# Transformer layer with two FFNs, latent attention and a state-space branch

A Trainium2 kernel in Tile, and a series of changes to it. Each change is traced through the code, then its result is given.

The kernel runs one layer over 1024 tokens: a feed-forward block, a branch of latent attention beside a state-space scan with gates, a second feed-forward block and a gated projection, with residuals and layer norms between them. Most matrix products split each float32 operand into a high and a low `F32R` part on the Scalar and Vector engines, and the PE sums three products in PSUM. The feed-forward blocks use a seven-product block scheme whose operand differences the Vector engine forms, `ffn_down` forming its own in place. PSUM is shared between two two-bank `up` tiles and four one-bank `dn` tiles, and large operands rotate through tagged SBUF slots. The order of engines and DMAs comes from the recorded reads and writes of each tile, with `tc.issue_after` adding queue order in a few places.

## The inputs

The reference program's inputs, by name, type and shape:

~~~text
x: float32 [1, 1024, 1024]
p: float32 [1, 1, 1024, 256]
ffn1_w1: float32 [1, 1024, 2816]
ffn1_w3: float32 [1, 1024, 2816]
ffn1_w2: float32 [1, 2816, 1024]
ln1_g: float32 [1, 1024]
ln1_b: float32 [1, 1024]
w_in: float32 [1, 1024, 3232]
q_norm_g: float32 [1, 384]
kv_norm_g: float32 [1, 256]
w_uq: float32 [1, 384, 8, 96]
w_uk: float32 [1, 256, 8, 64]
w_uv: float32 [1, 256, 8, 64]
w_o_attn: float32 [1, 512, 1024]
ssm_lam_re_f: float32 [1, 32, 64]
ssm_lam_im_f: float32 [1, 32, 64]
ssm_log_dt_f: float32 [1, 32]
ssm_b_re_f: float32 [1, 32, 64, 16]
ssm_b_im_f: float32 [1, 32, 64, 16]
ssm_c_re_f: float32 [1, 32, 16, 64]
ssm_c_im_f: float32 [1, 32, 16, 64]
ssm_lam_re_b: float32 [1, 32, 64]
ssm_lam_im_b: float32 [1, 32, 64]
ssm_log_dt_b: float32 [1, 32]
ssm_b_re_b: float32 [1, 32, 64, 16]
ssm_b_im_b: float32 [1, 32, 64, 16]
ssm_c_re_b: float32 [1, 32, 16, 64]
ssm_c_im_b: float32 [1, 32, 16, 64]
ssm_d: float32 [1, 32, 16]
w_glu: float32 [1, 512, 512]
w_o_ssm: float32 [1, 512, 1024]
w_out: float32 [1, 1024, 1024]
ln2_g: float32 [1, 1024]
ln2_b: float32 [1, 1024]
ffn2_w1: float32 [1, 1024, 2816]
ffn2_w3: float32 [1, 1024, 2816]
ffn2_w2: float32 [1, 2816, 1024]
ln3_g: float32 [1, 1024]
ln3_b: float32 [1, 1024]
ple_w_proj: float32 [1, 256, 1024]
ple_w_gate: float32 [1, 1024, 1024]
ln4_g: float32 [1, 1024]
ln4_b: float32 [1, 1024]
~~~

## The kernel

This version passes the check below. Parts that the changes do not touch are left out, as marked.

~~~python
from contextlib import ExitStack
from itertools import chain
import concourse.bass as bass
from concourse import mybir
from concourse.masks import make_identity
from concourse._compat import with_exitstack
F32 = mybir.dt.float32
F32R = mybir.dt.float32r
BF16 = mybir.dt.bfloat16
I32 = mybir.dt.int32
AF = mybir.ActivationFunctionType
ALU = mybir.AluOpType
AX = mybir.AxisListType
PSUM = bass.MemoryType.PSUM
DRAM = bass.MemoryType.DRAM
ALPHA = 2.0 ** 0.25
LN_EPS = 1e-5
RMS_EPS = 1e-6
D = 1024
NF = 22
HEADS = 8
SCALE = 96.0 ** -0.5
CH = 3
HB = 3
RAW = 4
NP = NF // 2
DUOS = [(p, min(2, NP - p)) for p in range(0, NP, 2)]
@with_exitstack
def layer_kernel(ctx, tc, A):
    nc = tc.nc
    enter = ctx.enter_context
    V, S, G, PE = nc.vector, nc.scalar, nc.gpsimd, nc.tensor
    cst = enter(tc.tile_pool(name="cst", bufs=1))
    wts = enter(tc.tile_pool(name="wts", bufs=3))
    xts = enter(tc.tile_pool(name="xts", bufs=4))
    sml = enter(tc.tile_pool(name="sml", bufs=4))
    dram = enter(tc.tile_pool(name="dram", bufs=1, space=DRAM))
    pup = enter(tc.tile_pool(name="pup", bufs=2, space=PSUM))
    pdn = enter(tc.tile_pool(name="pdn", bufs=4, space=PSUM))
    idt = cst.tile([128, 128], F32, name="idt")
    make_identity(nc, idt)
    def split(src, hi, lo):
        a = S.activation(hi, src, AF.Copy)
        return a, V.tensor_tensor(out=lo, in0=src, in1=hi.bitcast(F32), op=ALU.subtract)
    def load_raw(src, n=1024, note=None):
        raw = wts.tile([128, n], F32, tag="raw", bufs=RAW, name="raw")
        dma = nc.sync.dma_start(raw, src)
        if note is not None:
            note.append(dma)
        return raw
    def wload(src, tag="u", pool=None, bufs=None, n=1024):
        pool = pool or wts
        raw = load_raw(src, n)
        hi = pool.tile([128, n], F32R, tag=tag if tag == "v" else tag + "h", bufs=bufs, name="whi")
        lo = pool.tile([128, n], F32R, tag=tag if tag == "v" else tag + "l", bufs=bufs, name="wlo")
        split(raw, hi, lo)
        return hi, lo
    def mm3(out, pairs):
        n, last = 0, 3 * len(pairs) - 1
        for (ah, al), (bh, bl) in pairs:
            for a, b in ((ah, bh), (ah, bl), (al, bh)):
                PE.matmul(out, lhsT=a, rhs=b, start=(n == 0), stop=(n == last))
                n += 1
    def xtiles():
        hi = [xts.tile([128, 8, 512], F32R, tag="x", name="xhi") for _ in range(2)]
        lo = [xts.tile([128, 8, 512], F32R, tag="x", name="xlo") for _ in range(2)]
        return hi, lo
    def up(ps, w, xT, h):
        wh, wl = w
        mm3(ps, [((wh[:, k * 128:k * 128 + 128], wl[:, k * 128:k * 128 + 128]),
                  (xT[0][h][:, k, :], xT[1][h][:, k, :])) for k in range(8)])
    def up_pair(ps, ws, xT, h):
        for k in range(8):
            ks = slice(k * 128, k * 128 + 128)
            for p, (wh, wl) in zip(ps, ws):
                for i, (a, b) in enumerate(((wh, xT[0]), (wh, xT[1]), (wl, xT[0]))):
                    PE.matmul(p, lhsT=a[:, ks], rhs=b[h][:, k, :],
                              start=(k == 0 and i == 0), stop=(k == 7 and i == 2))
    def ln_params(t, g, b):
        for i, src in enumerate((g, b)):
            nc.sync.dma_start(t[:, i, :], src.to_broadcast([128, D]))
        return t[:, 0, :], t[:, 1, :]
    def layer_norm(a, sums, gt, bt, pool, out=None):
        nm, sq, v, y, rs = [sml.tile([128, 1], F32, tag=f"ln{i}", name=f"ln{i}") for i in range(5)]
        V.tensor_scalar(out=nm, in0=sums[:, 0:1], scalar1=sums[:, 1:2], scalar2=-1.0 / D,
                        op0=ALU.add, op1=ALU.mult)
        scratch = pool.tile([128, 1024], BF16, tag="s", bufs=2, name="scr")
        S.activation(scratch, a, AF.Square, bias=nm, accum_out=sq)
        V.tensor_scalar(out=v, in0=sq, scalar1=1.0 / D, scalar2=LN_EPS, op0=ALU.mult, op1=ALU.add)
        S.activation(sq, v, AF.Sqrt)
        V.reciprocal(y, sq)
        V.tensor_tensor(out=sq, in0=y, in1=y, op=ALU.mult)
        V.tensor_tensor(out=sq, in0=sq, in1=v, op=ALU.mult)
        V.tensor_scalar(out=sq, in0=sq, scalar1=-0.5, scalar2=1.5, op0=ALU.mult, op1=ALU.add)
        V.tensor_tensor(out=rs, in0=y, in1=sq, op=ALU.mult)
        cs = [slice(0, 1024)] if out is None else [slice(c, c + 512) for c in (0, 512)]
        for c in cs:
            V.scalar_tensor_tensor(out=a[:, c], in0=a[:, c], scalar=nm, in1=gt[:, c], op0=ALU.add, op1=ALU.mult)
        for c in cs:
            V.scalar_tensor_tensor(out=a[:, c], in0=a[:, c], scalar=rs, in1=bt[:, c], op0=ALU.mult, op1=ALU.add)
            if out is not None:
                nc.sync.dma_start(out[:, c], a[:, c])
    def transpose_in(a, j, xT, late):
        hi, lo = xT
        h, c = divmod(j, 4)
        cs = slice(c * 128, c * 128 + 128)
        n = 4 if late else 8
        for k0 in range(0, 8, n):
            t = (pdn if late else pup).tile([128, n * 128], F32, tag="dn" if late else "up", name="tln")
            for k in range(n):
                PE.transpose(t[:, k * 128:k * 128 + 128], a[:, (k0 + k) * 128:(k0 + k) * 128 + 128], idt)
            split(t.rearrange("p (k n) -> p k n", k=n), hi[h][:, k0:k0 + n, cs], lo[h][:, k0:k0 + n, cs])
    def blocks_of(xa, tb, tc_, td):
        a, b = slice(0, 4), slice(4, 8)
        return {1: [t[:, a, :] for t in xa], 2: [t[:, b, :] for t in xa],
                6: [t[:, a, :] for t in tb], 5: [t[:, b, :] for t in tb],
                7: [t[:, a, :] for t in tc_], 3: [t[:, b, :] for t in tc_],
                4: [td[:, a, :], td[:, b, :]]}
    def turned(srcs):
        t = pup.tile([128, 512 * len(srcs)], F32, tag="up", name="tln")
        for i, src in enumerate(srcs):
            for k in range(4):
                PE.transpose(t[:, i * 512 + k * 128:i * 512 + k * 128 + 128], src[:, k * 128:k * 128 + 128], idt)
        return t.rearrange("p (k n) -> p k n", n=128)
    def transpose_blocks(a, j, X):
# ... lines 126 to 132 left out
        split(t[:, 4:8, :], tc_[0][:, 4:8, cs], tc_[1][:, 4:8, cs])
    def differences(b11, b21, b12, b22):
        V.tensor_tensor(out=b22, in0=b22, in1=b12, op=ALU.subtract)
        V.tensor_tensor(out=b12, in0=b12, in1=b11, op=ALU.subtract)
        V.tensor_tensor(out=b11, in0=b22, in1=b11, op=ALU.add)
        V.tensor_tensor(out=b21, in0=b21, in1=b11, op=ALU.subtract)
    behind_splits = []
    def norm_in(steps, acc, gt, bt, xT, pool, done=None, lag=3, blocks=False):
        ready = []
        def bring(late):
            j = ready.pop(0)
            if blocks:
                transpose_blocks(acc, j, xT)
            else:
                transpose_in(acc[j], j, xT, late)
            if done:
                done(j)
        def finish(n=8):
            while ready and n:
                bring(True)
                n -= 1
        for j, sums in steps:
            with ExitStack() as after:
                for i in behind_splits:
                    after.enter_context(tc.issue_after(i.ins))
                layer_norm(acc[j], sums, gt, bt, pool)
            ready.append(j)
            if len(ready) > lag and ready[0] < 4:
                bring(False)
        return finish
    def down(acc, hs, ws, first, last):
        for j in range(8):
            sums = sml.tile([128, 2], F32, tag="sums", bufs=8, name="sums")
            for n in range(2):
                js, ns = slice(j * 128, j * 128 + 128), slice(n * 512, n * 512 + 512)
                p = pdn.tile([128, 512], F32, tag="dn", name="pd")
                mm3(p, [((h[0][:, js], h[1][:, js]), (w[0][:, ns], w[1][:, ns]))
                        for h, w in zip(hs, ws)])
                a = acc[j][:, ns]
                if first or last:
                    V.scalar_tensor_tensor(out=a, in0=a, scalar=ALPHA if first else 1.0, in1=p,
                                           op0=ALU.mult, op1=ALU.add,
                                           accum_out=sums[:, n:n + 1] if last else None)
                else:
                    V.tensor_tensor(out=a, in0=a, in1=p, op=ALU.add)
            yield j, sums
    def prod(out, a, b, first):
        n = 0
        for k in range(4):
            ks = slice(k * 128, k * 128 + 128)
            for x, y in ((a[0], b[0]), (a[0], b[1]), (a[1], b[0])):
                PE.matmul(out, lhsT=x[:, ks], rhs=y[:, k, :], start=(first and n == 0), stop=(n == 11),
                          skip_group_check=True)
                n += 1
    def slabs_in(src, p):
        return load_raw(src[p]), load_raw(src[p + NP])
    def sums_of(fp, r1, r2, hl=None):
        l, r = slice(0, 512), slice(512, 1024)
        if hl is None:
            hl = [wts.tile([128, 1024], F32R, tag=t, name=n) for t, n in (("uh", "whi"), ("ul", "wlo"))]
            split(r1, *hl)
        c = fp.tile([128, 1024], F32, tag="v", bufs=4, name="c")
        V.tensor_tensor(out=c[:, r], in0=r2[:, l], in1=r2[:, r], op=ALU.add)
        V.tensor_tensor(out=c[:, l], in0=c[:, r], in1=r1[:, l], op=ALU.subtract)
        sh, sl = [wts.tile([128, 1024], F32R, tag=t, name=n) for t, n in (("uh", "shi"), ("ul", "slo"))]
        split(c, sh, sl)
        V.tensor_tensor(out=r2[:, l], in0=r1[:, l], in1=r2[:, l], op=ALU.subtract)
        th, tl = [fp.tile([128, 1024], F32R, tag="v", bufs=4, name=n) for n in ("thi", "tlo")]
        split(r2, th, tl)
        V.tensor_tensor(out=r1[:, l], in0=r1[:, r], in1=c[:, l], op=ALU.subtract)
        f = fp.tile([128, 1024], F32R, tag="v", bufs=4, name="fhl")
# ... lines 204 to 207 left out
    def plain(B, ws, half, row, s):
        u, g = [pdn.tile([128, 512], F32, tag="dn", name=n) for n in ("pu", "pg")]
# ... lines 210 to 220 left out
    def ffn_up(fp, X, w1, w3, hd, first):
        l, r = slice(0, 512), slice(512, 1024)
        def big(name):
            return fp.tile([128, 1024], F32, tag="a", bufs=8, name=name)
        def product(A, B, left, right, d21, begun):
            x, z = begun
            y = pup.tile([128, 512], F32, tag="up", name="py")
# ... lines 228 to 239 left out
        def banks():
            return [pdn.tile([128, 512], F32, tag="dn", name=n) for n in ("px", "pz")]
        def start(A, B):
            x, z = banks()
            prod(x, A[1], B[1], True)
            prod(z, A[2], B[2], True)
            return x, z
        def finish(p, s1, s2):
            c1, c2 = big("c1"), big("c2")
            V.tensor_tensor(out=c1[:, l], in0=s1[:, r], in1=s2[:, r], op=ALU.add)
            V.tensor_tensor(out=c1[:, r], in0=c1[:, l], in1=s1[:, l], op=ALU.subtract)
            V.tensor_tensor(out=c2[:, l], in0=s1[:, l], in1=s1[:, r], op=ALU.subtract)
            V.tensor_tensor(out=c2[:, r], in0=s2[:, l], in1=c1[:, r], op=ALU.subtract)
            for i, t in ((1, s1[:, l]), (2, s2[:, l]), (4, s2[:, r]), (5, c1[:, l]), (6, c1[:, r]),
                         (7, c2[:, l]), (3, c2[:, r])):
                nc.sync.dma_start(hd[i - 1][p // 2][:, p % 2, :], t)
# ... lines 256 to 268 left out
            def times(x):
                V.scalar_tensor_tensor(out=s2[:, l], in0=s2[:, l], scalar=0.5, in1=x, op0=ALU.mult, op1=ALU.mult)
# ... lines 271 to 275 left out
    def ffn_down(fp, acc, x0, hd, w2, homes, hs):
        W, ends = {}, {}
        sums = [sml.tile([128, 2], F32, tag="sums", bufs=8, name="sums") for _ in range(8)]
        def block(i, q):
            p, n = DUOS[q]
            t, o = (W[i], p) if p < 8 else (ends[i[0]], 3 * i[1] + p - 8)
            return t[:, o:o + n, :]
        def fetch(i):
            if i[0] not in ends:
                ends[i[0]] = homes["end", i[0]]("w2e", F32)
            W[i] = homes[i]("w2w", F32)
            for q in range(len(DUOS)):
                p, n = DUOS[q]
                behind(lambda: nc.sync.dma_start(block(i, q), w2[i[0], i[1]][:, p:p + n, :]))
        def behind(load):
            if hs:
                with tc.issue_after(hs[-1].ins):
                    load()
            else:
                load()
        X = [pdn.tile([128, 512], F32, tag="dn", name="pd") for _ in range(4)]
        follows = {1: 5, 5: 6, 6: 3, 3: 7, 7: 2, 2: 4}
        ahead = None
        def hload(i, q):
            n = DUOS[q][1] * 512
            return load_raw(hd[i - 1][q].rearrange("p a b -> p (a b)")[:, 0:n], n, hs)
        def add(out, j, n, ps, first, last):
            a = acc[j][:, n * 512:n * 512 + 512]
            if first or last:
                V.scalar_tensor_tensor(out=a, in0=a, scalar=ALPHA if first else 1.0, in1=ps, op0=ALU.mult, op1=ALU.add,
                                       accum_out=sums[j][:, n:n + 1] if last else None)
            else:
                V.tensor_tensor(out=a, in0=a, in1=ps, op=ALU.add)
        b11, b12, b21, b22 = (0, 0), (0, 1), (1, 0), (1, 1)
        stages = ((1, 0, True, [(0, 0, True, False)]), (5, 1, True, [(4, 1, True, False)]),
                  (6, 0, False, [(0, 1, True, False)]), (3, 1, False, [(0, 1, False, True)]),
                  (7, 0, False, [(4, 1, False, True)]), (2, 1, True, [(0, 0, False, True)]),
                  (4, 0, False, [(4, 0, True, True)]))
        want = {1: b11, 5: b12, 6: b22, 2: b21}
        right = {1: b11, 5: b11, 6: b11, 3: b22, 7: b12, 2: b21, 4: b11}
        less = {5: (b12, b11), 6: (b22, b11), 7: (b22, b12), 4: (b21, b11)}
        for i, bank, fresh, reads in stages:
            if i == 1:
                fetch(want[i])
            if bank == 1 and fresh:
                yy = [pup.tile([128, 1024], F32, tag="up", name="pdy") for _ in range(2)]
                Y = [t[:, c:c + 512] for t in yy for c in (0, 512)]
            P = Y if bank else X
            held = []
            for q, (p, n) in enumerate(DUOS):
                if q == 0:
                    h = ahead or hload(i, 0)
                else:
                    h = hload(i, q)
                if q == len(DUOS) - 1 and i != 4:
                    ahead = hload(follows[i], 0)
                if q == 2 and i != 4 and follows[i] in want:
                    fetch(want[follows[i]])
                if q == 4 and i in (1, 5):
                    for j in range(4):
                        behind(lambda: nc.sync.dma_start(acc[j + (i == 5) * 4], x0[j + (i == 5) * 4]))
                w = block(right[i], q)
                if i in less:
                    x, y = (block(b, q) for b in less[i])
                    V.tensor_tensor(out=w, in0=x, in1=y, op=ALU.subtract)
                hh, hl = [wts.tile([128, 1024], F32R, tag=t, name=o) for t, o in (("uh", "hh"), ("ul", "hl"))]
                wh, wl = [fp.tile([128, 1024], F32R, tag="v", bufs=4, name=o) for o in ("wh", "wl")]
                split(h[:, 0:n * 512], hh[:, 0:n * 512], hl[:, 0:n * 512])
                last = split(w, *[t[:, 0:n * 512].rearrange("p (a b) -> p a b", a=n) for t in (wh, wl)])
                held.append((p, n, hh, hl, wh, wl))
                if i == 4 and 0 < q < 5:
                    behind_splits[:] = last
                    yield q - 1, sums[q - 1]
                    behind_splits.clear()
                if i == 4 and q == 4:
                    continue
                def part(t, first_p=held[0][0]):
                    for p, n, hh, hl, wh, wl in held:
                        for a in range(n):
                            ts = slice(a * 512 + t * 128, a * 512 + t * 128 + 128)
                            ws = slice(a * 512, a * 512 + 512)
                            for m, (x, y) in enumerate(((hh, wh), (hh, wl), (hl, wh))):
                                PE.matmul(P[t], lhsT=x[:, ts], rhs=y[:, ws], start=(fresh and p + a == 0 and m == 0),
                                          stop=(p + a == NP - 1 and m == 2), skip_group_check=True)
                for t in range(4):
                    part(t)
                    if q == len(DUOS) - 1:
                        for j, nn, first, last in reads:
                            add(None, j + t, nn, P[t], first, last)
                        if i == 4:
                            yield 4 + t, sums[4 + t]
                held = []
    def tok(t):
        return t.rearrange("(p j) d -> j p d", j=8)
    gad = dram.tile([8, 128, 1024], F32, name="gad")
    gbd = dram.tile([8, 128, 1024], F32, name="gbd")
    mbd = dram.tile([8, 128, 1024], F32, name="mbd")
    latd = dram.tile([6, 128, 1024], F32, name="latd")
    rmsd = dram.tile([2, 1, 1024], F32, name="rmsd")
    ud = dram.tile([4, 128, 1024], F32, name="ud")
    zd = dram.tile([4, 128, 1024], F32, name="zd")
    def half(state, h):
        for w, p in zip(*state):
            up(p[:, h * 512:h * 512 + 512], w, x1T, h)
    def begin(jobs):
        state = ([wload(A[src][m]) for src, m, _, _ in jobs],
                 [pup.tile([128, 1024], F32, tag="up", name="pg") for _ in jobs])
        half(state, 0)
        return state
    def project(ev, jobs, state=None):
        state = state or begin(jobs)
        half(state, 1)
        for (_, m, func, dst), p in zip(jobs, state[1]):
            o = ev.tile([128, 1024], F32, tag="ev", bufs=2, name="og")
            S.activation(o, p, func)
            nc.sync.dma_start(dst[m], o)
        return o
    gates = ([("w_gb", m, AF.Sigmoid, gbd) for m in range(8)]
             + [("w_ga", m, AF.Sigmoid, gad) for m in range(8)])
    x1d = dram.tile([8, 128, 1024], F32, name="x1d")
    def xx(name, dt=F32R, shape=(128, 8, 512)):
        return xts.tile(list(shape), dt, tag="x", name=name)
    hd = dram.tile([7, 6, 128, 2, 512], F32, name="hd")
    with tc.tile_pool(name="f1", bufs=1, reuse_waits="tile") as fp:
        def fx(name, dt=F32R, shape=(128, 8, 512)):
            return fp.tile(list(shape), dt, tag="x", bufs=3, name=name)
# ... lines 402 to 404 left out
        def first1():
            ws = []
            for name in ("ffn1_w1", "ffn1_w3"):
                raw = load_raw_tile()
                hl = [wts.tile([128, 1024], F32R, tag=t, name=n) for t, n in (("uh", "whi"), ("ul", "wlo"))]
                ws.append((raw, hl, A[name][0]))
            def part(c):
                for raw, (hi, lo), src in ws:
                    nc.sync.dma_start(raw[:, c], src[:, c])
                    split(raw[:, c], hi[:, c], lo[:, c])
            raws = [[None] * 4, [None] * 4]
            def bring(h, kp):
                raw = raws[h][kp] = fp.tile([128, 2, 512], F32, tag="a", bufs=8, name="rawx")
                for i in range(2):
                    nc.sync.dma_start(raw[:, i], A["xT"][h, :, 2 * kp + i, :])
                return raw
# ... lines 421 to 432 left out
            more.append([fp.tile([128, 1024], F32R, tag="v", bufs=4, name=n) for n in ("whi", "wlo")])
# ... lines 434 to 450 left out
            for row, s in ((1, s2), (0, s1)):
                last.append(plain(X1, w, 1, row, s[:, r]))
                next(last[-1]), next(last[-1])
            for _ in last[0]:
# ... lines 455 to 457 left out
            def ends():
                for _ in last[1]:
                    pass
                for kp in range(2):
                    split(raws[0][kp + 2], td[:, 2 * kp:2 * kp + 2], td[:, 2 * kp + 4:2 * kp + 6])
            return (s1, s2), ends
        def load_raw_tile():
            return wts.tile([128, 1024], F32, tag="raw", bufs=RAW, name="raw")
        ffn_up(fp, X1, A["ffn1_w1"], A["ffn1_w3"], hd, first1)
        acc = [fp.tile([128, 1024], F32, tag="a", bufs=8, name="acc") for _ in range(8)]
        homes = {(0, 0): fx, ("end", 0): fx, (0, 1): xx, (1, 1): xx, ("end", 1): xx, (1, 0): xx}
        hs = []
        dn = ffn_down(fp, acc, tok(A["x"]), hd, A["ffn1_w2"], homes, hs)
        def spill(j):
            nc.sync.dma_start(x1d[j], acc[j])
        first = next(dn)
        with tc.issue_after(hs[-8].ins):
            ln = ln_params(fx("ln", F32, (128, 2, 1024)), A["ln1_g"], A["ln1_b"])
        x1T = xtiles()
        finish = norm_in(chain([first], dn), acc, *ln, x1T, fp, spill, 2)
        us = [wload(A["w_u"][m]) if m < 3 else wload(A["w_u"][m], "v", fp, 4) for m in range(4)]
        for h in range(2):
            if h == 0:
                ps = [t[:, c:c + 512] for t in [pup.tile([128, 1024], F32, tag="up", name="pu") for _ in range(2)]
                      for c in (0, 512)]
            else:
                ps = [pdn.tile([128, 512], F32, tag="dn", name="pu") for _ in range(4)]
            for c in (0, 256) if h == 0 else (None,):
                for w, p in zip(us, ps):
                    if c is None:
                        up(p, w, x1T, h)
                    else:
                        mm3(p[:, c:c + 256], [(tuple(t[:, k * 128:k * 128 + 128] for t in w),
                                               tuple(t[0][:, k, c:c + 256] for t in x1T)) for k in range(8)])
            if h == 0:
                finish()
            for m, p in enumerate(ps):
                o = fp.tile([128, 512], F32, tag="s", bufs=2, name="ou")
                S.activation(o, p, AF.Copy)
                nc.sync.dma_start(ud[m][:, h * 512:h * 512 + 512], o)
    def latents(ev, tp):
        ones = tp.tile([128, 1], F32, name="ones")
        V.memset(ones, 1.0)
        def t(i, shape=(128, 512)):
            return tp.tile(list(shape), F32, tag=("WTr", "WTi", "M")[i], bufs=2, name="r")
        def squares(i, m0, n):
            tot = [t(0), t(0)]
            for m in range(m0, m0 + n):
                o = project(ev, [("w_lat", m, AF.Copy, latd)])
                for h in range(2):
                    sq = tot[h] if m == m0 else t(1)
                    S.activation(sq, o[:, h * 512:h * 512 + 512], AF.Square)
                    if m > m0:
                        last = V.tensor_tensor(out=tot[h], in0=tot[h], in1=sq, op=ALU.add)
            return tot, last
        def roots(i, n, tot):
            p = pdn.tile([128, 512], F32, tag="dn", name="pms")
            for j in range(8):
                PE.matmul(p[:, j:j + 1], lhsT=tot[j // 4][:, j % 4 * 128:j % 4 * 128 + 128], rhs=ones,
                          start=True, stop=True)
            v, s, y = [sml.tile([128, 8], F32, tag=f"rms{k}", bufs=2, name="rms") for k in range(3)]
            V.tensor_scalar(out=v, in0=p[:, 0:8], scalar1=1.0 / (128 * n), scalar2=RMS_EPS,
                            op0=ALU.mult, op1=ALU.add)
            S.activation(s, v, AF.Sqrt)
            V.reciprocal(y, s)
            V.tensor_tensor(out=s, in0=y, in1=y, op=ALU.mult)
            V.tensor_tensor(out=s, in0=s, in1=v, op=ALU.mult)
            V.tensor_scalar(out=s, in0=s, scalar1=-0.5, scalar2=1.5, op0=ALU.mult, op1=ALU.add)
            V.tensor_tensor(out=y, in0=y, in1=s, op=ALU.mult)
            nc.sync.dma_start(rmsd[i].rearrange("a (j p) -> p (a j)", j=8), y)
        q, _ = squares(0, 0, 3)
        kv, last = squares(1, 3, 2)
        roots(0, 3, q)
        project(ev, [("w_lat", 5, AF.Copy, latd)])
        roots(1, 2, kv)
        return last
    def attention(ap, ssm_out, second):
        Ps, qs, vts, pts, wq = {}, {}, {}, {}, []
        ap.tile([128, 1024], F32, tag="P", bufs=3, name="P0")
        tab = ap.tile([128, 1024], F32, name="tab")
        kt = [[ap.tile([128, 1024], F32R, name=f"k{e}{i}") for i in range(2)] for e in range(2)]
# ... lines 539 to 549 left out
        def values(hd):
            w = wload(A["w_uv"][hd // 4], n=512)
            vt = bp.tile([128, 8, 512], F32R, tag="vt", bufs=1, name="vt")
            for j in range(8):
                p = pdn.tile([128, 512], F32, tag="dn", name="pv")
# ... lines 555 to 561 left out
        def keys(pr):
            w = wload(A["w_uk"][pr], n=256)
            for h in range(2):
                sl = slice(h * 512, h * 512 + 512)
                p = pdn.tile([128, 512], F32, tag="dn", name="pk")
# ... lines 567 to 571 left out
        def queries(hd, h):
            e = hd % 2
            R = (even, odd)[e]
            if h == 0:
                wq[:] = wload(A["w_uq"][hd], n=384)
                qs[hd] = [ap.tile([128, 1024], F32R, tag=t, bufs=2, name=t) for t in ("qh", "ql")]
# ... lines 578 to 582 left out
            p = pdn.tile([128, 512], F32, tag="dn", name="pq")
            mm3(p, [(tuple(t[:, k * 128:k * 128 + 128] for t in wq),
                     (cq[k][0][:, sl], cq[k][1][:, sl])) for k in range(3)])
            t = ap.tile([128, 512], F32, tag="qt", bufs=2, name="qt")
# ... lines 587 to 593 left out
        def weights(i):
# ... lines 595 to 599 left out
            p = pup.tile([128, 1024], F32, tag="up", name="ps")
# ... lines 601 to 603 left out
            mx = sml.tile([128, 1], F32, tag="mx", name="mx")
            sm = sml.tile([128, 1], F32, tag="sm", name="sm")
            V.reduce_max(mx, p, axis=AX.X)
            V.tensor_scalar(out=mx, in0=mx, scalar1=-SCALE, scalar2=None, op0=ALU.mult)
            P = ap.tile([128, 1024], F32, tag="P", bufs=3, name="P")
# ... lines 609 to 612 left out
        def turn(i):
            P = Ps.pop(i)
            if i % 2 == 0:
                where = [("pt0", "pt1"), ("ps0", "ps1")][i % 4 // 2], ("pt0", "pt1")
                pts[i // 2] = [[bp.tile([128, 4, 256], F32R, tag=tag, name="pt", bufs=2 if tag[1] == "t" else 1)
                                for tag in tags] for tags in where]
            cs = slice((i % 2) * 128, (i % 2) * 128 + 128)
            for q in range(2):
                tp = pdn.tile([128, 512], F32, tag="dn", name="tpp")
# ... lines 622 to 626 left out
        def mix(i):
# ... lines 628 to 630 left out
            p = pdn.tile([128, 512], F32, tag="dn", name="pov")
# ... lines 632 to 636 left out
            o = ap.tile([128, 256], F32, tag="o", bufs=2, name="o")
# ... lines 638 to 664 left out
        Oh, Ol = [xts.tile([128, 4, 1024], F32R, tag="x", name="mx") for _ in range(2)]
# ... lines 666 to 677 left out
    def slab4(w, i):
        return [tuple(t[:, (i * 4 + k) * 128:(i * 4 + k) * 128 + 128] for t in w) for k in range(4)]
    aside, left = ExitStack(), ExitStack()
    pool = lambda stack, name, **kw: stack.enter_context(
        tc.tile_pool(name=name, bufs=1, reuse_waits="tile", **kw))
    sp = pool(left, "s5")
    s5p = pool(left, "s5p")
    step = s5_branch(tc, A, ud, zd, sp, s5p, dram, pdn, idt)
    next(step)
    step.send(latents(sp, s5p))
    for t in range(8):
        if t:
            next(step)
        for _ in range(1 if t in (0, 7) else 2):
            project(sp, [gates.pop(0)])
    job = [gates.pop(0)]
    begun = begin(job)
    last = next(step)
    with tc.issue_after(last.ins):
        project(sp, job, begun)
        project(sp, gates)
    zh, zl = [xts.tile([128, 4, 1024], F32R, tag="x", name="zs") for _ in range(2)]
    for m in range(4):
        for h in range(2):
            cs = slice(h * 512, h * 512 + 512)
            t = s5p.tile([128, 512], F32, tag=("c_re", "c_im", "bb_re", "bb_im", "T1r", "T1i", "Wr", "Wi")[2 * m + h],
                         name="zi")
            nc.sync.dma_start(t, zd[m][:, cs])
            split(t, zh[:, m, cs], zl[:, m, cs])
    left.close()
    ckp, shs = pool(aside, "ckp", side="right"), ExitStack()
    shp = pool(shs, "shp", side="right")
    sh, sl_ = [shp.tile([128, 4, 1024], F32R, name=n) for n in ("sh", "sl")]
    with tc.tile_pool(name="s5z", bufs=1, reuse_waits="tile") as zp:
        gq = zp.tile([128, 5], F32, name="gq")
# ... lines 713 to 715 left out
        for m in range(4):
            z = zp.tile([128, 1024], F32, tag="zT", bufs=4, name="zT")
            nc.sync.dma_start(z, zd[m])
            zT.append(z)
        lat, rstd = {}, {}
        for i, ms in ((1, (3, 4)), (0, (0, 1, 2))):
            r = zp.tile([128, 1024], F32, tag="rms", bufs=2, name="rms")
            nc.sync.dma_start(r, rmsd[i].to_broadcast([128, 1024]))
            for m in ms:
                lat[m] = zp.tile([128, 1024], F32, tag="lat", bufs=5, name="lat")
                nc.sync.dma_start(lat[m], latd[m])
                rstd[m] = r
        for m in range(4):
            w = wg[m // 2]
            p = pup.tile([128, 1024], F32, tag="up", name="pglu")
            for h in range(2):
                cs = slice(h * 512, h * 512 + 512)
                mm3(p[:, cs], [(wk, (zh[:, k, cs], zl[:, k, cs])) for k, wk in enumerate(slab4(w, m % 2))])
                s = zp.tile([128, 512], F32, tag="sg", bufs=2, name="sg")
# ... lines 735 to 737 left out
        ca, cb = [xts.tile([128, 4, 1024], F32R, tag="x", name="mx") for _ in range(2)]
        ckl = ckp.tile([128, 2, 1024], F32R, name="ckl")
# ... lines 740 to 747 left out
    def ssm_out(ms):
        for mm in ms:
            w = wload(A["w_o_ssm"][mm])
            for m in (2 * mm, 2 * mm + 1):
                if m % 4 == 0:
                    gt[:] = [xts.tile([128, 4, 1024], F32, tag="x", name="gb")]
# ... lines 754 to 756 left out
                p = pup.tile([128, 1024], F32, tag="up", name="pyb")
# ... lines 758 to 763 left out
    def second():
        shs.close()
        return pool(aside, "mlb", side="right")
# ... lines 767 to 769 left out
    x2d = dram.tile([8, 128, 1024], F32, name="x2d")
    fa = enter(tc.tile_pool(name="fa", bufs=1, reuse_waits="tile"))
    with tc.tile_pool(name="f2", bufs=1, reuse_waits="tile") as fp:
        acc = [fa.tile([128, 1024], F32, tag="a", bufs=8, name="acc") for _ in range(8)]
        for j in range(8):
            nc.sync.dma_start(acc[j], x1d[j])
        gt, bt = ln_params(fp.tile([128, 2, 1024], F32, name="ln"), A["ln2_g"], A["ln2_b"])
        mg = []
        def merge(m, w, hs, ws):
            ws.append(wload(A["w_out"][m], "d", fp, CH))
            if m % 4 == 0:
                mg[:] = [xts.tile([128, 4, 1024], F32, tag="x", name="mg") for _ in range(2)]
# ... lines 782 to 785 left out
            hh = fp.tile([128, 1024], F32R, tag="hh", bufs=HB, name="mh")
            hl = fp.tile([128, 1024], F32R, tag="hl", bufs=HB, name="ml")
            hs.append((hh, hl))
            p = pup.tile([128, 1024], F32, tag="up", name="pya")
            for h in range(2):
                sl = slice(h * 512, h * 512 + 512)
                mm3(p[:, sl], [(wk, (Oh[:, k, sl], Ol[:, k, sl])) for k, wk in enumerate(slab4(w, m % 2))])
                t = fp.tile([128, 512], F32, tag="s", bufs=2, name="mt")
# ... lines 794 to 812 left out
        X2 = [xa, tb, None, None]
        def store(j):
            nc.sync.dma_start(x2d[j], acc[j])
        finish = norm_in(chain([first], steps), acc, gt, bt, X2, fp, store, 3, True)
    fb = enter(tc.tile_pool(name="fb", bufs=1, reuse_waits="tile"))
    class Both:
        def tile(self, *args, **kw):
            return (fa if kw.get("tag") == "a" else fb).tile(*args, **kw)
    def x16(name, dt=F32R, shape=(128, 8, 512)):
        return fb.tile(list(shape), dt, tag="x", bufs=3, name=name)
# ... lines 823 to 825 left out
    def first2():
        l, r = slice(0, 512), slice(512, 1024)
        w = [[None, None], [None, None]]
        for row, i, name in ((0, 0, "ffn2_w1"), (0, 1, "ffn2_w3"), (1, 0, "ffn2_w1"), (1, 1, "ffn2_w3")):
            if row and i:
                hl = [fp.tile([128, 1024], F32R, tag="v", bufs=4, name=n) for n in ("whi", "wlo")]
# ... lines 832 to 835 left out
        s1, s2 = [wts.tile([128, 1024], F32, tag="raw", bufs=RAW, name="raw") for _ in range(2)]
# ... lines 837 to 869 left out
    acc = [fa.tile([128, 1024], F32, tag="a", bufs=8, name="acc") for _ in range(8)]
# ... lines 871 to 886 left out
    for n in range(2):
        ns = slice(n * 512, n * 512 + 512)
        def extra(i, src):
            if n == 0:
                hl = [fp.tile([128, 1024], F32R, tag="v", bufs=4, name=m) for m in ("whi", "wlo")]
            else:
                hl = [wq[:, 2 * i + e, :] for e in range(2)]
            split(load_raw(src), *hl)
            return hl
        wg = [extra(0, A["ple_w_gate"][n, i]) if i > 2 else wload(A["ple_w_gate"][n, i]) for i in range(4)]
        wp = extra(1, A["ple_w_proj"][n])
        for j in range(8):
# ... lines 899 to 902 left out
            p = pdn.tile([128, 512], F32, tag="dn", name="pgate")
# ... lines 904 to 906 left out
            q = pdn.tile([128, 512], F32, tag="dn", name="pproj")
            mm3(q, [((pT[k][0][:, js], pT[k][1][:, js]),
                     tuple(w[:, k * 512:k * 512 + 512] for w in wp)) for k in range(2)])
            s = fp.tile([128, 512], F32, tag="s", bufs=2, name="gs")
            S.activation(s, p, AF.Sigmoid)
            V.tensor_tensor(out=s, in0=s, in1=q, op=ALU.mult)
            if n == 0:
                sums4.append(sml.tile([128, 2], F32, tag="sums", bufs=8, name="sums4"))
# ... lines 915 to 923 left out
MAGIC = 12582912.0
def s5_branch(tc, A, ud, zd, keep, pool, dram, pdn, idt):
    nc = tc.nc
    V, S, G, PE = nc.vector, nc.scalar, nc.gpsimd, nc.tensor
    MUL, ADD, SUB = ALU.mult, ALU.add, ALU.subtract
    def tile(shape, tag, bufs=1, dt=F32):
        return pool.tile([128] + shape, dt, tag=tag, bufs=bufs, name=tag)
    def load(name, shape):
        t = tile(shape, name)
        nc.sync.dma_start(t, A[name])
        return t
    slots, room = {}, []
    def t32(name):
        if name not in slots:
            if not room:
                t = tile([16, 32], ("t2", "t3", "Xr")[len(slots) // 16])
                room.extend(t[:, i, :] for i in range(16))
            slots[name] = room.pop()
        return slots[name]
    def tt(out, a, b, op, eng=G):
        eng.tensor_tensor(out=out, in0=a, in1=b, op=op)
    def ts(out, a, s1, op0, s2=None, op1=None, eng=G):
        if op1 is None:
            eng.tensor_scalar(out=out, in0=a, scalar1=s1, scalar2=None, op0=op0)
        else:
            eng.tensor_scalar(out=out, in0=a, scalar1=s1, scalar2=s2, op0=op0, op1=op1)
    def stt(out, a, s, b, op0, op1, eng=G):
        if eng is V:
            V.scalar_tensor_tensor(out=out, in0=a, scalar=s, in1=b, op0=op0, op1=op1)
            return
        w = pool.tile([128, 32], F32, tag="w", bufs=2, name="w")
        G.tensor_scalar(out=w, in0=a, scalar1=s, scalar2=None, op0=op0)
        G.tensor_tensor(out=out, in0=w, in1=b, op=op1)
    def horner(out, x, coef, eng=G):
        ts(out, x, coef[-1], MUL, eng=eng)
        for c in coef[-2::-1]:
            stt(out, out, c, x, ADD, MUL, eng)
    def exp(out, x):
        q, r, p, z = t32("eq"), t32("er"), t32("ep"), t32("ez")
        ei = pool.tile([128, 32], I32, tag="ei", bufs=1, name="ei")
# ... lines 964 to 975 left out
    def floor_half(out, x):
        ts(out, x, 0.5, MUL, -0.25, ADD)
        ts(out, out, MAGIC, ADD)
        ts(out, out, MAGIC, SUB)
    def sincos(sn, cs, x):
# ... lines 981 to 1005 left out
        tt(cs, p2, h0, MUL, V)
    def cmul(outr, outi, a, b, tmp, eng=G):
        tt(outr, a[0], b[0], MUL, eng)
        tt(tmp, a[1], b[1], MUL, eng)
        tt(outr, outr, tmp, SUB, eng)
        tt(outi, a[0], b[1], MUL, eng)
        tt(tmp, a[1], b[0], MUL, eng)
        tt(outi, outi, tmp, ADD, eng)
    cr, ci = load("c_re", [32, 16]), load("c_im", [32, 16])
    br, bi = tile([32, 16], "bb_re"), tile([32, 16], "bb_im")
    PV = [tile([32, 8], f"PV{i}") for i in range(2)]
    PW = [tile([32, 8], f"PW{i}") for i in range(2)]
# ... lines 1018 to 1048 left out
    def bc(t, n):
        return t[:, :, None].to_broadcast([128, 32, n])
    bigs = {V: tile([32, 16], "v1"), G: tile([32, 16], "v2")}
    def tmp(n, eng=G):
        return bigs[eng][:, :, 0:n]
# ... lines 1054 to 1074 left out
    def normed(a, b):
        tt(x3, a, a, MUL)
        tt(x4, b, b, MUL)
        tt(x3, x3, x4, ADD)
        ts(x3, x3, -0.5, MUL, 1.5, ADD)
        tt(a, a, x3, MUL)
        tt(b, b, x3, MUL)
# ... lines 1082 to 1085 left out
    normed(*wa)
    for T, n in ((T1, 16), (T2, 8)):
        G.memset(T[0][:, :, 0], 1.0)
        G.memset(T[1][:, :, 0], 0.0)
        m = 1
        while m < n:
            cmul(T[0][:, :, m:2 * m], T[1][:, :, m:2 * m], (T[0][:, :, 0:m], T[1][:, :, 0:m]),
                 (bc(wa[0], m), bc(wa[1], m)), tmp(m))
            cmul(*wb, wa, wa, x3)
            wa, wb = wb, wa
            m *= 2
# ... lines 1097 to 1101 left out
    kd = dram.tile([8, 64, 240], F32, name="kd")
    def gen(t):
        ss = slice(4 * t, 4 * t + 4)
        B4 = [128, 4, 8, 16]
        def x(a):
            return a[:, ss, :, None].to_broadcast(B4)
        def y(a):
            return a[:, ss, None, :].to_broadcast(B4)
        g1, g2 = tile([4, 8, 16], "v1"), tile([4, 8, 16], "v2")
        Vr, Vi = tile([4, 8, 16], "Vr", 2), tile([4, 8, 16], "Vi", 2)
        tt(Vr, x(PV[0]), y(cr), MUL, V)
        tt(g1, x(PV[1]), y(ci), MUL, V)
        tt(Vr, Vr, g1, SUB, V)
        tt(Vi, x(PV[0]), y(cn), MUL, V)
        tt(g1, x(PV[1]), y(cr), MUL, V)
        tt(Vi, Vi, g1, SUB, V)
        Wr, Wi = tile([4, 8, 16], "Wr"), tile([4, 8, 16], "Wi")
        cmul(Wr, Wi, (x(PW[0]), x(PW[1])), (y(br), y(bi)), g1, V)
        WT = []
        for w, tag in ((Wr, "WTr"), (Wi, "WTi")):
            ps = pdn.tile([128, 512], F32, tag="dn", name="pw")
            for s in range(4):
                PE.transpose(ps[:, s * 128:s * 128 + 128], w[:, s].rearrange("p a b -> p (a b)"), idt)
            o = tile([4, 128], tag, 2)
            S.activation(o, ps.rearrange("p (s n) -> p s n", s=4), AF.Copy)
            WT.append(o)
        Vf = [v.rearrange("p s a b -> p s (a b)") for v in (Vr, Vi)]
        for src, o in zip((br, bi), bd):
            for d, r in enumerate((fw, bw)):
                S.activation(o[r, :, 64 * d:64 * d + 16], src[r, ss, :], AF.Copy)
        bz = [o.rearrange("p g x -> p (g x)") for o in bd]
        pk = pdn.tile([128, 512], F32, tag="dn", name="pkx")
        for g in range(4):
            for i in range(2):
                PE.matmul(pk[:, 0:128], lhsT=bz[i][:, 112 * g:112 * g + 128], rhs=Vf[i][:, g, :],
                          start=(g == 0 and i == 0), stop=(g == 3 and i == 1))
        K = tile([240], "K")
        S.activation(K[fw, 0:128], pk[bw, 0:128], AF.Copy)
        S.activation(K[fw, 128:240], pk[fw, 16:128], AF.Copy)
        c = slice(112, 128)
        tt(K[0:64, c], K[0:64, c], pk[0:64, 0:16], ADD, V)
# ... lines 1143 to 1145 left out
        M = tile([4, 128], "M", 2)
# ... lines 1147 to 1149 left out
        C_, S_ = tile([4, 8, 16], "Cw"), tile([4, 8, 16], "Sw")
        with tc.issue_after(tie.ins) if t == 0 else ExitStack():
            cmul(C_, S_, (x(T2[0]), x(T2[1])), (y(T1[0]), y(T1[1])), g2, V)
        CS = [o.rearrange("p s a b -> p s (a b)") for o in (C_, S_)]
        return Vf, WT, M, CS
    def scan(t, ops):
        Vf, WT, M, (C_, S_) = ops
        E = []
        for i in range(2):
            e = pdn.tile([128, 512], F32, tag="dn", name="pe")
            ev = e.rearrange("p (s n) -> p s n", s=4)
            for g in range(4):
                u = U[:, 4 * t + g, :]
                for d, r in enumerate((fw, bw)):
                    PE.matmul(ev[r, g, :], lhsT=WT[i][:, g, r], rhs=u if d == 0 else u[:, ::-1],
                              start=True, stop=True)
            E.append(ev)
        t1, t2, t3, t4 = [tile([4, 128], f"t{i}") for i in range(4)]
        h, b = slice(1, 128), slice(0, 127)
        for o in (t1, t3):
            G.memset(o[:, :, 0], 0.0)
        tt(t1[:, :, h], E[0][:, :, b], C_[:, :, h], MUL, V)
        tt(t2[:, :, h], E[1][:, :, b], S_[:, :, h], MUL, V)
        tt(t1[:, :, h], t1[:, :, h], t2[:, :, h], ADD, V)
        tt(t3[:, :, h], E[1][:, :, b], C_[:, :, h], MUL, V)
        tt(t4[:, :, h], E[0][:, :, b], S_[:, :, h], MUL, V)
        tt(t3[:, :, h], t3[:, :, h], t4[:, :, h], SUB, V)
        X = x1, x3 = tile([4, 128], "Xr"), tile([4, 128], "Xi")
        for o, d in ((x1, t1), (x3, t3)):
            for s in range(4):
                V.tensor_tensor_scan(out=o[:, s, :], data0=r8[:, 4 * t + s:4 * t + s + 1].to_broadcast([128, 128]),
                                     data1=d[:, s, :], initial=0.0, op0=MUL, op1=ADD)
        tt(t1, x1, C_, MUL, V)
        tt(t2, x3, S_, MUL, V)
        tt(t3, x3, C_, MUL, V)
        tt(t4, x1, S_, MUL, V)
        for o, x, y, op in ((X[0], t1, t2, SUB), (X[1], t3, t4, ADD)):
            tt(x, x, y, op, V)
            S.activation(o[fw], x[fw], AF.Copy)
            S.activation(o[bw, :, ::-1], x[bw], AF.Copy)
        return X
    def read_out(t, ops, X):
        Vf, _, M, _ = ops
        yp = pdn.tile([128, 512], F32, tag="dn", name="py")
# ... lines 1194 to 1204 left out
    U = keep.tile([128, 32, 128], F32, name="U")
# ... lines 1206 to 1212 left out
    for t in range(8):
        X = scan(t, ops)
# ... lines 1215 to 1219 left out
def pack(inputs):
# ... lines 1221 to 1223 left out
    def slab(w):
        k, m = w.shape
        return w.reshape(k // 128, 128, m // 128, 128).transpose(2, 1, 0, 3).reshape(m // 128, 128, k)
    def slab2(w):
        t = slab(w)
        m, _, k = t.shape
        return t.reshape(m // 2, 2, 128, k).transpose(0, 2, 1, 3).reshape(m // 2, 128, 2 * k)
    def rows2(w):
        k, n = w.shape
        return w.reshape(k // 256, 2, 128, n).transpose(0, 2, 1, 3).reshape(k // 256, 128, 2 * n)
# ... lines 1234 to 1267 left out
    def lanes(name):
        return np.stack([a[f"ssm_{name}_f"][0], a[f"ssm_{name}_b"][0]])
# ... lines 1270 to 1278 left out
    out["eye16"] = np.tile(np.eye(16, dtype=np.float32), (8, 1))
# ... lines 1280 to 1287 left out
def kernel(**inputs):
# ... lines 1289 to 1293 left out
    for name, a in pack(inputs).items():
        arrays[f"in_{name}_dram"] = a
        aps[name] = nc.dram_tensor(f"in_{name}_dram", a.shape, mybir.dt.from_np(a.dtype),
                                   kind="ExternalInput").ap()
    aps["out"] = nc.dram_tensor("out_0_dram", (1024, 1024), F32, kind="ExternalOutput").ap()
# ... lines 1299 to 1303 left out
~~~

## The check

Each version is built for the chip and then run in the instruction-level simulator with its race detector on. The run must end, and the outputs must be finite and agree with the reference within bounds. A version can fail by a data race (a PSUM bank conflict among them), a semaphore race, a deadlock, NaN or inf, wrong values, a read of memory that it has not written, or a refusal by the build. The simulator fills memory that was never written with NaN and refuses most reads of bytes that still belong to an earlier tile. Tile gives a tile its slot at its first write; tiles of one tag take their slots in the order in which the code first writes them, while other ready work may be reordered; a deadlock over slots is found when the kernel is built.

## Change 1, to the kernel above

~~~diff
--- before.py
+++ after.py
@@ -313,7 +313,7 @@
                   (4, 0, False, [(4, 0, True, True)]))
         want = {1: b11, 5: b12, 6: b22, 2: b21}
         right = {1: b11, 5: b11, 6: b11, 3: b22, 7: b12, 2: b21, 4: b11}
-        less = {5: (b12, b11), 6: (b22, b11), 7: (b22, b12), 4: (b21, b11)}
+        less = {5: (b12, b11), 6: (b22, b11), 7: (b22, b12)}
         for i, bank, fresh, reads in stages:
             if i == 1:
                 fetch(want[i])
~~~

The entry for stage 4 is dropped from `less` in `ffn_down`, so that stage no longer subtracts in place and splits `block(b11, q)` as it finds it. Two things are to be checked: whether `block(b11, q)` already holds `b21` minus the value stage 6 left when stage 4 splits it, and whether the tiles `W[b21]` and `ends` are still released in an order that lets later tiles take their slots.

Stage 5 has the entry `5: (b12, b11)` and takes `b11` as its right operand, so the in-place subtraction leaves b12 − b11 in `block(b11, q)`. Stage 6 writes b22 minus that over it. Stages 3, 7 and 2 use `b22`, `b12` and `b21` as `w` and never write `b11`. In stage 4 `if i in less:` is now false, so `split` takes b22 − b12 + b11, and no line has brought b21 into it.

Stage 4 adds into `X`, and its `reads` entry `(4, 0, True, True)` moves the sum into columns 0:512 of `acc[4]` to `acc[7]`. `X` there holds stages 1, 6, 7 and 4, and none of them has b21 as an operand. The product of `hd[3]` with b21 is missing, and the rest of the operand has the opposite sign.

`W[b21]` and the b21 tail in `ends[1]` are now read last by stage 2's `split`, at `q` 3 and 5. They are released earlier, so later `xts` tiles only wait less. Slots hold; rows 4 to 7 are normalized from wrong sums and reach the output wrong.

Verdict: it gives wrong values.

Result: the version gave wrong values.

~~~text
output 0 (1, 1024, 1024): relative error 9.236e-01 (under 2e-2 is asked for); farthest at (0, 471, 111): -30.801271438598633 for 24.845428466796875
~~~

## Change 2, to the kernel above

~~~diff
--- before.py
+++ after.py
@@ -343,6 +343,8 @@
                 split(h[:, 0:n * 512], hh[:, 0:n * 512], hl[:, 0:n * 512])
                 last = split(w, *[t[:, 0:n * 512].rearrange("p (a b) -> p a b", a=n) for t in (wh, wl)])
                 held.append((p, n, hh, hl, wh, wl))
+                if i == 2:
+                    V.tensor_tensor(out=block(b11, q), in0=w, in1=block(b11, q), op=ALU.subtract)
                 if i == 4 and 0 < q < 5:
                     behind_splits[:] = last
                     yield q - 1, sums[q - 1]
~~~

Stage 2 of `ffn_down` gains a Vector subtraction that overwrites `block(b11, q)` with `w` minus its old contents, after `w` is split. Two things are to be checked: whether the subtraction that `less[4]` makes in stage 4 still finds in `block(b11, q)` the operand it needs, and whether `w` in stage 2 is the landed, unmodified `b21` block for every `q`, the tail in `ends` included.

After stage 6, `block(b11, q)` holds T = b22 − (b12 − b11); stages 3 and 7 do not touch it. In stage 2 the new line stores b21 − T there. Stage 4 still finds 4 in `less`, with `4: (b21, b11)`, so `x` is b21 and `y` is now b21 − T. The subtraction writes b21 − (b21 − T) = T into `w`. Stage 4 needs b21 − T and splits T: the two subtractions cancel b21.

For the second place, `right` maps 2 to `b21` and `less` has no key 2, so `w` is the fetched block with nothing written over it. For `q` 0 to 3 it lies in `W[b21]`. For `q` 4 and 5 it lies in `ends[1]` at offsets 0 and 2, apart from the b22 tail, which starts at 3. The new line reads after the fetch by the recorded dependency, so its inputs are right.

The fault is therefore in the operand alone. Stage 4 adds `hd[3]` times T to `X`, and `add` puts it into columns 0:512 of `acc[4]` to `acc[7]`, where the product with b21 is then absent. The values are wrong.

Verdict: it gives wrong values.

Result: the version gave wrong values.

~~~text
output 0 (1, 1024, 1024): relative error 9.236e-01 (under 2e-2 is asked for); farthest at (0, 471, 111): -30.8012638092041 for 24.845428466796875
~~~

## Change 3, to the kernel above

~~~diff
--- before.py
+++ after.py
@@ -1109,12 +1109,8 @@
             return a[:, ss, None, :].to_broadcast(B4)
         g1, g2 = tile([4, 8, 16], "v1"), tile([4, 8, 16], "v2")
         Vr, Vi = tile([4, 8, 16], "Vr", 2), tile([4, 8, 16], "Vi", 2)
-        tt(Vr, x(PV[0]), y(cr), MUL, V)
-        tt(g1, x(PV[1]), y(ci), MUL, V)
-        tt(Vr, Vr, g1, SUB, V)
-        tt(Vi, x(PV[0]), y(cn), MUL, V)
-        tt(g1, x(PV[1]), y(cr), MUL, V)
-        tt(Vi, Vi, g1, SUB, V)
+        cmul(Vr, Vi, (x(PV[0]), x(PV[1])), (y(cr), y(ci)), g1, V)
+        V.tensor_scalar(out=Vi, in0=Vi, scalar1=-1.0, scalar2=None, op0=MUL)
         Wr, Wi = tile([4, 8, 16], "Wr"), tile([4, 8, 16], "Wi")
         cmul(Wr, Wi, (x(PW[0]), x(PW[1])), (y(br), y(bi)), g1, V)
         WT = []
@@ -1128,7 +1124,7 @@
         Vf = [v.rearrange("p s a b -> p s (a b)") for v in (Vr, Vi)]
         for src, o in zip((br, bi), bd):
             for d, r in enumerate((fw, bw)):
-                S.activation(o[r, :, 64 * d:64 * d + 16], src[r, ss, :], AF.Copy)
+                V.tensor_copy(o[r, :, 64 * d:64 * d + 16], src[r, ss, :])
         bz = [o.rearrange("p g x -> p (g x)") for o in bd]
         pk = pdn.tile([128, 512], F32, tag="dn", name="pkx")
         for g in range(4):
@@ -1148,8 +1144,7 @@
             nc.sync.dma_start(M[i * 16:i * 16 + 16],
                               kd[t].rearrange("(g c) e -> c g e", c=16)[:, :, (7 - i) * 16:(7 - i) * 16 + 128])
         C_, S_ = tile([4, 8, 16], "Cw"), tile([4, 8, 16], "Sw")
-        with tc.issue_after(tie.ins) if t == 0 else ExitStack():
-            cmul(C_, S_, (x(T2[0]), x(T2[1])), (y(T1[0]), y(T1[1])), g2, V)
+        cmul(C_, S_, (x(T2[0]), x(T2[1])), (y(T1[0]), y(T1[1])), g2, G)
         CS = [o.rearrange("p s a b -> p s (a b)") for o in (C_, S_)]
         return Vf, WT, M, CS
     def scan(t, ops):
~~~

In `gen`, `Vr` and `Vi` now come from `cmul` and a negation, the copies into `bd` move to the Vector engine, and `C_` and `S_` are computed on GpSimd without `issue_after(tie.ins)`. Two things are to be checked: whether the negated `Vi` equals the earlier one built from `cn`, and whether `C_`, `S_` and `g2` are ordered against all their other users without `tie`.

`cmul` gives `Vr` as PV[0]·cr − PV[1]·ci, the same three operations as the removed lines, and `Vi` as PV[0]·ci + PV[1]·cr, which the next line negates. The removed lines subtracted PV[1]·cr from PV[0]·cn. Both parts meet in `pk`, where the matmuls over `i` sum br·Vr + bi·Vi. PV[0]·cn − PV[1]·cr is, up to sign, the imaginary part that belongs to this `Vr` only if `cn` stands for −ci. Negation is exact in float32, so both forms agree.

`C_`, `S_` and `g2` are SBUF tiles, as are `T1` and `T2`. The Trainium skill ("GPSIMD Engine Reference") bars that engine from PSUM and lets each core work on its own 16 partitions, which is what these elementwise products need. `issue_after` adds only an order edge on an engine's queue. The reads of `C_` and `S_` by the Vector engine in `scan` wait through the recorded dependencies, and tags, slot counts and the order of first writes are unchanged.

The copies into `bd` keep partitions `r` on both sides. The values are unchanged.

Verdict: it passes the check.

Result: the version passed the check.

## Change 4, to the kernel above

~~~diff
--- before.py
+++ after.py
@@ -137,8 +137,8 @@
         V.tensor_tensor(out=b11, in0=b22, in1=b11, op=ALU.add)
         V.tensor_tensor(out=b21, in0=b21, in1=b11, op=ALU.subtract)
     behind_splits = []
-    def norm_in(steps, acc, gt, bt, xT, pool, done=None, lag=3, blocks=False):
-        ready = []
+    def norm_in(steps, acc, gt, bt, xT, pool, done=None, lag=3, blocks=False, hold=False):
+        ready, left = [], []
         def bring(late):
             j = ready.pop(0)
             if blocks:
@@ -147,11 +147,18 @@
                 transpose_in(acc[j], j, xT, late)
             if done:
                 done(j)
-        def finish(n=8):
+        def finish(n=8, late=True):
+            while left and late:
+                j, sums = left.pop(0)
+                layer_norm(acc[j], sums, gt, bt, pool)
+                ready.append(j)
             while ready and n:
                 bring(True)
                 n -= 1
         for j, sums in steps:
+            if hold and j > 3:
+                left.append((j, sums))
+                continue
             with ExitStack() as after:
                 for i in behind_splits:
                     after.enter_context(tc.issue_after(i.ins))
@@ -313,7 +320,7 @@
                   (4, 0, False, [(4, 0, True, True)]))
         want = {1: b11, 5: b12, 6: b22, 2: b21}
         right = {1: b11, 5: b11, 6: b11, 3: b22, 7: b12, 2: b21, 4: b11}
-        less = {5: (b12, b11), 6: (b22, b11), 7: (b22, b12), 4: (b21, b11)}
+        less = {5: (b12, b11), 6: (b22, b11), 7: (b22, b12)}
         for i, bank, fresh, reads in stages:
             if i == 1:
                 fetch(want[i])
@@ -343,6 +350,8 @@
                 split(h[:, 0:n * 512], hh[:, 0:n * 512], hl[:, 0:n * 512])
                 last = split(w, *[t[:, 0:n * 512].rearrange("p (a b) -> p a b", a=n) for t in (wh, wl)])
                 held.append((p, n, hh, hl, wh, wl))
+                if i == 2:
+                    V.tensor_tensor(out=block(b11, q), in0=w, in1=block(b11, q), op=ALU.subtract)
                 if i == 4 and 0 < q < 5:
                     behind_splits[:] = last
                     yield q - 1, sums[q - 1]
@@ -483,6 +492,8 @@
             else:
                 ps = [pdn.tile([128, 512], F32, tag="dn", name="pu") for _ in range(4)]
             for c in (0, 256) if h == 0 else (None,):
+                if c == 256:
+                    finish(late=False)
                 for w, p in zip(us, ps):
                     if c is None:
                         up(p, w, x1T, h)
@@ -524,13 +535,19 @@
             V.tensor_tensor(out=s, in0=s, in1=v, op=ALU.mult)
             V.tensor_scalar(out=s, in0=s, scalar1=-0.5, scalar2=1.5, op0=ALU.mult, op1=ALU.add)
             V.tensor_tensor(out=y, in0=y, in1=s, op=ALU.mult)
-            nc.sync.dma_start(rmsd[i].rearrange("a (j p) -> p (a j)", j=8), y)
+            def store():
+                q = pdn.tile([128, 512], F32, tag="dn", name="prs")
+                PE.transpose(q[0:8, 0:128], y, idt)
+                o = sp.tile([8, 128], F32, tag="ev", bufs=2, name="or")
+                S.activation(o, q[0:8, 0:128], AF.Copy)
+                nc.sync.dma_start(rmsd[i].rearrange("a (j p) -> (a j) p", j=8), o)
+            return store
         q, _ = squares(0, 0, 3)
         kv, last = squares(1, 3, 2)
-        roots(0, 3, q)
+        stores = [roots(0, 3, q)]
         project(ev, [("w_lat", 5, AF.Copy, latd)])
-        roots(1, 2, kv)
-        return last
+        stores.append(roots(1, 2, kv))
+        return last, stores
     def attention(ap, ssm_out, second):
         Ps, qs, vts, pts, wq = {}, {}, {}, {}, []
         ap.tile([128, 1024], F32, tag="P", bufs=3, name="P0")
@@ -684,12 +701,15 @@
     s5p = pool(left, "s5p")
     step = s5_branch(tc, A, ud, zd, sp, s5p, dram, pdn, idt)
     next(step)
-    step.send(latents(sp, s5p))
+    last, stores = latents(sp, s5p)
+    step.send(last)
     for t in range(8):
         if t:
             next(step)
         for _ in range(1 if t in (0, 7) else 2):
             project(sp, [gates.pop(0)])
+        while stores:
+            stores.pop(0)()
     job = [gates.pop(0)]
     begun = begin(job)
     last = next(step)
~~~

The stage 4 subtraction of `ffn_down` moves into stage 2, `norm_in` gains an unused `hold`, an earlier `finish(late=False)` is added, and the `rmsd` stores are deferred and go through a PE transpose. Two things are to be checked: whether `block(b11, q)` keeps its stage 2 result, unread by others, until stage 4 splits it, and whether each deferred `store` writes its own intact `y` to `rmsd` in the old layout.

Neither 2 nor 4 is now a key of `less`. In stage 2, for each of six `q`, `w` is the fetched b21 block, and the Vector engine writes `w` minus the stage 6 value over `block(b11, q)`: four times in `W[b11]`, twice in `ends[0]` at offsets 0 and 2. Stage 4 follows directly, and its `split` is the next access to those bytes, behind the write by dependency. The operand is b21 minus the stage 6 value, formed once.

Each call of `roots` has its own `i` and `y`. Tag `rms2` has `bufs=2` and there are two calls, so neither `y` is displaced before `stores.pop(0)()` at `t` 0. The transpose puts `y[p, j]` at row j, column p, and `(a j) p` stores that at j·128 + p, the address that `p (a j)` gave.

`hold` is False, so `left` stays empty. `finish(late=False)` finds rows 4 to 7 in `ready`, and `bring(True)` uses `dn` slots that `X` has released, while `ps` keeps both `up` slots. Every place holds.

Verdict: it passes the check.

Result: the version passed the check.

## Change 5, on top of change 4

~~~diff
--- before.py
+++ after.py
@@ -483,7 +483,7 @@
         with tc.issue_after(hs[-8].ins):
             ln = ln_params(fx("ln", F32, (128, 2, 1024)), A["ln1_g"], A["ln1_b"])
         x1T = xtiles()
-        finish = norm_in(chain([first], dn), acc, *ln, x1T, fp, spill, 2)
+        finish = norm_in(chain([first], dn), acc, *ln, x1T, fp, spill, 2, hold=True)
         us = [wload(A["w_u"][m]) if m < 3 else wload(A["w_u"][m], "v", fp, 4) for m in range(4)]
         for h in range(2):
             if h == 0:
~~~

The first `norm_in` is called with `hold=True`, so rows 4 to 7 are put in `left` and normalized only in the full `finish()`. Two things are to be checked: whether each column range of `x1T` half 0 is written, in code order, before the `c == 0` and `c == 256` matmuls read it, and whether `sums` and `acc` of rows 4 to 7 stay intact until `finish()` takes them.

With `lag` 2, the loop calls `bring(False)` for row 0 when row 2 arrives and for row 1 when row 3 arrives. Rows 4 to 7 take the `continue`, so `ready` ends as [2, 3]. `transpose_in` writes row j of half 0 at column j·128, so columns 0:256 are written before the `c` 0 matmuls. At `c == 256`, `finish(late=False)` skips `left` and brings rows 2 and 3, which fill 256:512 before the matmuls that read them. Both `up` slots belong to `ps` by then, but `bring(True)` takes `dn`, whose four slots `X` gave up at the stage 4 `add` calls.

The `continue` still drains `ffn_down`, so `acc[4]` to `acc[7]` get their last additions. Tag `sums` has `bufs=8` and `ffn_down` makes eight tiles, so each row keeps its own slot; tag `a` likewise holds eight `acc` tiles. No printed line between the loop and the full `finish()` writes either. There `layer_norm` takes them, and rows 4 to 7 fill half 1 before the `h` 1 matmuls. The order holds throughout.

Verdict: it passes the check.

Result: the version passed the check.

## Change 6, on top of change 5

~~~diff
--- before.py
+++ after.py
@@ -156,9 +156,6 @@
                 bring(True)
                 n -= 1
         for j, sums in steps:
-            if hold and j > 3:
-                left.append((j, sums))
-                continue
             with ExitStack() as after:
                 for i in behind_splits:
                     after.enter_context(tc.issue_after(i.ins))
~~~

The test on `hold` is removed from the loop of `norm_in`, so every row is normalized as its step arrives and `left` stays empty. Two things are to be checked: whether all eight rows are still brought into `x1T` exactly once before the matmuls that read them, and whether the transposes that `finish(late=False)` now makes for rows 4 to 7 can get their `dn` and `x1T` slots at that point.

Each of the eight steps now reaches `ready.append(j)`. `lag` is 2, so rows 0, 1, 2 and 3 are brought when rows 2, 3, 4 and 5 arrive; at rows 6 and 7 the test `ready[0] < 4` fails and `ready` ends as [4, 5, 6, 7]. All of half 0 is therefore written inside `norm_in`, before either column range is multiplied. `finish(late=False)` at `c == 256` pops rows 4 to 7, and the later `finish()` finds `ready` and `left` empty. Each row is brought once, half 1 before the `h` 1 matmuls.

Those four late rows need two `dn` tiles each, eight through four slots. `X` held the four slots, and its last readers are the stage 4 `add` calls, which the drained loop has passed; each transposed tile is then released by its own `split`. The two `up` slots kept by `ps` are not asked for. `hi[1]` and `lo[1]` are first written here. `hi[0]` and `lo[0]` use two of the four `xts` slots, and the weight tiles that held all four before were last read in stages 7 and 2, so two are free. No wait closes on itself.

Verdict: it passes the check.

Result: the version passed the check.

## Change 7, on top of change 5

~~~diff
--- before.py
+++ after.py
@@ -320,7 +320,7 @@
                   (4, 0, False, [(4, 0, True, True)]))
         want = {1: b11, 5: b12, 6: b22, 2: b21}
         right = {1: b11, 5: b11, 6: b11, 3: b22, 7: b12, 2: b21, 4: b11}
-        less = {5: (b12, b11), 6: (b22, b11), 7: (b22, b12)}
+        less = {5: (b12, b11), 6: (b22, b11), 7: (b22, b12), 4: (b21, b11)}
         for i, bank, fresh, reads in stages:
             if i == 1:
                 fetch(want[i])
@@ -350,8 +350,6 @@
                 split(h[:, 0:n * 512], hh[:, 0:n * 512], hl[:, 0:n * 512])
                 last = split(w, *[t[:, 0:n * 512].rearrange("p (a b) -> p a b", a=n) for t in (wh, wl)])
                 held.append((p, n, hh, hl, wh, wl))
-                if i == 2:
-                    V.tensor_tensor(out=block(b11, q), in0=w, in1=block(b11, q), op=ALU.subtract)
                 if i == 4 and 0 < q < 5:
                     behind_splits[:] = last
                     yield q - 1, sums[q - 1]
~~~

The subtraction that forms the stage 4 operand in `block(b11, q)` moves from stage 2 back to stage 4, through `less[4]`. Two things are to be checked: whether `block(b11, q)` still holds the stage 6 value and is subtracted from `b21` exactly once, and whether `W[b21]` and `ends[1]` can keep their `xts` slots through stage 4 while the `x1T` tiles of half 0 are first written.

Stage 6 leaves b22 − (b12 − b11) in `block(b11, q)`. Stage 3 reads `b22`, stage 7 writes `b12`, and stage 2, with its added line gone, only splits `b21`. So the stage 6 value is still there when stage 4 meets `4: (b21, b11)`. The subtraction writes b21 minus it into `w` once for each `q`, ahead of the `split` that reads `w`.

Tag `x` of `xts` has `bufs=4`, filled by `W[b12]`, `ends[1]`, `W[b22]` and `W[b21]`. `W[b12]` and `W[b22]` are last read in stage 7 at `q` 3, since their tails lie in `ends`. `hi[0]` and `lo[0]` are first written when row 0 is brought, during stage 4 at `q` 3, and can take those two slots.

Stage 4 keeps reading `W[b21]` up to `q` 3 and `ends[1]` up to `q` 5. `hi[1]` and `lo[1]` get slots only at their first write. With `hold=True` that is row 4 inside the full `finish()`, after the generator is drained, and by then both slots are free. The operand and the slots hold.

Verdict: it passes the check.

Result: the version passed the check.
